# A change to a kernel

A Trainium2 kernel in Tile. Each change is traced through the code before it is run; then its result is given, and at the end why.

## The inputs

From the reference program:

~~~python
D_MODEL = 1024
BATCH = 1
SEQ = 256
DEPTH = 4
HEAD_DIM = 64
N_HEADS = D_MODEL // HEAD_DIM
D_FF = 2816
NORM_EPS = 1e-6
N_MIXERS = 3
REL_BUCKETS = 32
REL_MAX_DIST = 1024
QBLK = 128
A_KV_HEADS = 2
A_WINDOW = 128
B_KV_GROUPS = 4
CMP_LEN = 32
CMP_STRIDE = 16
CMP_HIDDEN = 256
SLC_BLK = 64
SLC_TOPK = 16
B_WINDOW = 512
B_QCHUNK = 128
MOBA_BLK = 256
MOBA_TOPK = 3
MOBA_QCHUNK = 64
NEG = -1e30
TINY = 1e-30
A_IN = N_HEADS * HEAD_DIM + 2 * A_KV_HEADS * HEAD_DIM
B_IN = N_HEADS * HEAD_DIM + 6 * B_KV_GROUPS * HEAD_DIM + 3 * N_HEADS
C_IN = 3 * N_HEADS * HEAD_DIM
N_A_LAYERS = (DEPTH + 2) // 3
N_B_LAYERS = (DEPTH + 1) // 3
N_C_LAYERS = DEPTH // 3
kernel_name = "hybrid_swa_nsa_moba_macaron"
_drawn_inputs = setup_inputs
def setup_inputs(seed: int = 0) -> dict:
    key = jax.random.key(seed)
    ks = jax.random.split(key, 16)
    f32 = jnp.float32
    hd = N_HEADS * HEAD_DIM
    def nrm(k, shape, fan_in):
        return jax.random.normal(k, shape, f32) * fan_in ** -0.5
    return {
        "x": jax.random.normal(ks[0], (BATCH, SEQ, D_MODEL), f32),
        "rel_bias": 0.5 * jax.random.normal(ks[1], (REL_BUCKETS, N_HEADS), f32),
        "norm_g": 1.0 + 0.05 * jax.random.normal(ks[2], (DEPTH, 6, D_MODEL), f32),
        "ffn_w_in": nrm(ks[3], (DEPTH, 2, D_MODEL, 2 * D_FF), D_MODEL),
        "ffn_w_out": nrm(ks[4], (DEPTH, 2, D_FF, D_MODEL), D_FF),
        "a_w_in": nrm(ks[5], (N_A_LAYERS, D_MODEL, A_IN), D_MODEL),
        "a_w_out": nrm(ks[6], (N_A_LAYERS, hd, D_MODEL), hd),
        "a_sinks": jax.random.normal(ks[7], (N_A_LAYERS, N_HEADS), f32),
        "b_w_in": nrm(ks[8], (N_B_LAYERS, D_MODEL, B_IN), D_MODEL),
        "b_w_out": nrm(ks[9], (N_B_LAYERS, hd, D_MODEL), hd),
        "b_cmp_pos": 0.5 * jax.random.normal(ks[10], (N_B_LAYERS, 2, CMP_LEN, HEAD_DIM), f32),
        "b_cmp_w1": nrm(ks[11], (N_B_LAYERS, 2, CMP_LEN * HEAD_DIM, CMP_HIDDEN), CMP_LEN * HEAD_DIM),
        "b_cmp_w2": nrm(ks[12], (N_B_LAYERS, 2, CMP_HIDDEN, HEAD_DIM), CMP_HIDDEN),
        "c_w_in": nrm(ks[13], (N_C_LAYERS, D_MODEL, C_IN), D_MODEL),
        "c_w_out": nrm(ks[14], (N_C_LAYERS, hd, D_MODEL), hd),
    }
def setup_inputs(seed=0):
    import zlib
    import numpy as np
    out = dict(_drawn_inputs(seed))
    spreads = {}
    factors = {}
    for name, (base, spread) in spreads.items():
        noise = np.random.default_rng([zlib.crc32(name.encode()), seed]).standard_normal(out[name].shape)
        drawn = base * np.exp(spread * noise) if base else spread * noise
        out[name] = __import__('jax').numpy.asarray(drawn.astype(out[name].dtype))
    for name, factor in factors.items():
        out[name] = (out[name] * factor).astype(out[name].dtype)
    return out
~~~

## The kernel

This version passes the check below.

~~~python
from contextlib import ExitStack
import numpy as np
import concourse.bass as bass
import concourse.tile as tile
from concourse import mybir
from concourse.masks import make_identity
from concourse._compat import with_exitstack
F32 = mybir.dt.float32
F32R = mybir.dt.float32r
BF16 = mybir.dt.bfloat16
AF = mybir.ActivationFunctionType
ALU = mybir.AluOpType
P = 128
D = 1024
SEQ = 256
DEPTH = 4
D_FF = 2816
KC = D // P
H = 16
DH = 64
EPS = 1e-6
TINY = 1e-30
NEG = -1e30
SLAB = 2048
HALF = 1024
FB = 256
NBLK = D_FF // FB
NCMP = 15
CMP_HIDDEN = 256
LT = 384
SLOTS = 28
NPP = 4
NP2 = 5
LOMOD = 3
XPOOL = 0
LEAD = 3
NRAW = 4
SETUP = 8
ORDERED = {mybir.EngineType.PE}
GATE_SLAB = 112
GELU_C = 0.7978845608028654
BUCKET_FROM = [1, 2, 3, 4, 5, 6, 7, 8, 9, 10, 11, 12, 13, 14, 15, 16, 21, 27, 35, 46, 59, 77, 99,
               128, 166, 216, 280, 363, 470, 609, 790]
def const_tables():
    dist = 255 - np.arange(LT)
    hot = np.zeros((33, 2, LT), np.float32)
    bucket = np.searchsorted(np.array(BUCKET_FROM), np.maximum(dist, 0), side="right")
    hot[bucket, :, np.arange(LT)] = 1.0
    hot[32, 0, dist < 0] = NEG
    hot[32, 1, (dist < 0) | (dist >= 128)] = NEG
    t = np.arange(SEQ).reshape(2, P)
    n = np.arange(16)
    ok = (16 * n[None, None, :] + 31 <= t[:, :, None]) & (n < NCMP)[None, None, :]
    cm = np.stack([np.where(ok, 0.0, NEG), np.where(ok, 1.0, 0.0)], 2).astype(np.float32)
    cm = np.ascontiguousarray(cm.transpose(1, 0, 2, 3))
    bm = (np.arange(P)[:, None] // 16 == np.arange(8)[None, :]).astype(np.float32)
    return hot.reshape(33, 2 * LT), cm, bm
def slabs_in(w, blocks):
    out = []
    wk = w.reshape(KC, P, -1)
    for cols in blocks:
        blk = np.concatenate([wk[:, :, a:b] for a, b in cols], axis=2).transpose(1, 0, 2)
        n = blk.shape[2]
        per = SLAB // n if n > 128 else KC
        for k in range(0, KC, per):
            s = blk[:, k:k + per].reshape(P, -1)
            if s.shape[1] < SLAB:
                s = np.concatenate([s, np.zeros((P, SLAB - s.shape[1]), s.dtype)], axis=1)
            out.append(s)
    return out
def slabs_out(w):
    k = w.shape[0] // 256
    return list(w.reshape(k, 2, P, D).transpose(0, 2, 1, 3).reshape(k, P, SLAB))
def ffn_slabs(w_in, w_out):
    ins = slabs_in(w_in, [[(b * FB, (b + 1) * FB), (D_FF + b * FB, D_FF + (b + 1) * FB)]
                          for b in range(NBLK)])
    outs = slabs_out(w_out)
    got = []
    for b in range(NBLK):
        got += ins[2 * b:2 * b + 2]
        if b:
            got.append(outs[b - 1])
    got.append(outs[NBLK - 1])
    return got
def five(n):
    return [[(512 * i, min(512 * (i + 1), n))] for i in range(-(-n // 512))]
def weight_slabs(v):
    got = []
    for i in range(DEPTH):
        kind, j = i % 3, i // 3
        got += ffn_slabs(v["ffn_w_in"][i, 0], v["ffn_w_out"][i, 0])
        if kind == 0:
            w = v["a_w_in"][j]
            got += slabs_in(w, [[(1024, 1280)], [(0, 512)], [(512, 1024)]])
            got += slabs_out(v["a_w_out"][j])
        elif kind == 1:
            w = v["b_w_in"][j]
            got += slabs_in(w, [[(0, 512)], [(512, 1024)], [(2560, 2608)], [(1024, 1536)]])
            got += slabs_in(w, [[(1536, 2048)], [(2048, 2560)]])
            got += slabs_out(v["b_w_out"][j])
        else:
            w = v["c_w_in"][j]
            got += slabs_in(w, [[(1024 + a, 1536 + a)] for a in (0, 512)]
                            + [[(2048 + a, 2560 + a)] for a in (0, 512)]
                            + [[(a, a + 512)] for a in (0, 512)])
            got += slabs_out(v["c_w_out"][j])
        got += ffn_slabs(v["ffn_w_in"][i, 1], v["ffn_w_out"][i, 1])
    return np.stack(got)
@with_exitstack
def trunk(ctx: ExitStack, tc: tile.TileContext, x, rel, gains, sinks, pos, w1, w2, wts, hot, cmask,
          bmask, out, scratch):
    nc = tc.nc
    XU = nc.gpsimd if XPOOL else nc.vector
    def pool(name, bufs, **kw):
        return ctx.enter_context(tc.tile_pool(name=name, bufs=bufs, **kw))
    const = pool("const", 1)
    praw = pool("praw", NRAW)
    p4 = pool("p4", SLOTS)
    p2 = pool("p2", NP2)
    pg = pool("pg", 2)
    pb = pool("pb", 3)
    pp = pool("pp", NPP)
    pf = pool("pf", 3)
    ph = pool("ph", 3)
    px = pool("px", 1)
    ps = pool("ps", 3)
    acc_ps = pool("acc_ps", 4, space=bass.MemoryType.PSUM)
    mm_ps = pool("mm_ps", 4, space=bass.MemoryType.PSUM)
    class Plan:
        clock = 0.0
        held = [0, 0, 0, 0]
        want = [3, 3, 0, 0]
        at = 0.0
        split = 0
        loaded = 0
        freed = 0
    plan = Plan()
    def pe(us):
        plan.clock += us
        return plan.clock
    def room():
        return (SLOTS - 2 * (plan.split - plan.freed)
                - sum(max(h, w) for h, w in zip(plan.held, plan.want)))
    def k4(who, shape, dtype=F32):
        plan.held[who] += 1
        assert sum(plan.held) + 2 * (plan.split - plan.freed) <= SLOTS
        return p4.tile(shape, dtype, tag="k4", name="k4")
    def drop(who, n=1):
        plan.held[who] -= n
    def k2(shape, dtype=F32):
        return p2.tile(shape, dtype, tag="k2", name="k2")
    def bank(shape, name):
        return mm_ps.tile(shape, F32, tag="mm", name=name)
    ident = const.tile([P, P], F32, name="ident")
    xt = [const.tile([P, D], F32, name=f"x{t}") for t in range(2)]
    mhalf = const.tile([P, 1], F32, name="mhalf")
    junk = const.tile([P, 512], BF16, name="junk")
    cm = const.tile([P, 2, 2, 16], F32, name="cm")
    bm = const.tile([P, 8], F32, name="bm")
    post = const.tile([P, 2, 16], F32, name="post")
    w2s = const.tile([P, 2, 2, 2, DH], F32, name="w2s")
    kcb = const.tile([P, 4, 16], F32, name="kcb")
    nsink = const.tile([P, 2, H], F32, name="nsink")
    def setup():
        relx = const.tile([33, H], F32, name="relx")
        hots = k4(3, [P, HALF])[:33, :2 * LT]
        nc.sync.dma_start(relx[0:32, :], rel)
        nc.vector.memset(relx[32:33, :], 1.0)
        nc.sync.dma_start(hots, hot)
        nc.sync.dma_start(cm, cmask)
        nc.sync.dma_start(bm, bmask)
        nc.sync.dma_start(post, pos)
        nc.sync.dma_start(w2s, w2)
        for a in range(2):
            nc.sync.dma_start(nsink[:, a, :], sinks[a:a + 1, :].broadcast_to([P, H]))
        yield plan.clock + 8, False
        rows = k4(3, [P, HALF])[:H, :2 * LT].rearrange("p (a b) -> p a b", a=2)
        for i in range(2):
            p = bank([P, 512], "tab")
            nc.tensor.matmul(p[:H, :LT], relx, hots[:, i * LT:(i + 1) * LT], start=True, stop=True)
            pe(0.65)
            nc.vector.tensor_copy(rows[:, i, :], p[:H, :LT])
        nc.vector.tensor_scalar_mul(nsink, nsink, -1.0)
        for i in (1, 0):
            for h in range(0, H, 4):
                nc.sync.dma_start(scratch[i, h:h + 4],
                                  rows[h:h + 4, i, :].unsqueeze(1).broadcast_to([4, P, LT]))
                yield plan.clock + 8, False
        drop(3, 2)
    halves = []
    last_half = []
    for i in range(wts.shape[0]):
        n = KC * 48 if i == GATE_SLAB else SLAB
        for half in range(-(-n // HALF)):
            halves.append((i, half, min(HALF, n - half * HALF)))
        last_half.append(len(halves))
    raws, parts, ready_at = {}, {}, {}
    def feed(urgent=False):
        while plan.loaded < min(len(halves), plan.split + NRAW):
            i, half, n = halves[plan.loaded]
            r = praw.tile([P, HALF], F32, tag="raw", name="raw")
            nc.sync.dma_start(r[:, :n], wts[i, :, half * HALF:half * HALF + n])
            raws[plan.loaded] = r
            plan.loaded += 1
        if (plan.split < len(halves) and (urgent or plan.clock >= plan.at + 1.2)
                and room() >= 2):
            i, half, n = halves[plan.split]
            r = raws.pop(plan.split)
            hi = p4.tile([P, HALF], F32R, tag="k4", name="hi")
            lo = p4.tile([P, HALF], F32R, tag="k4", name="lo")
            nc.scalar.activation(hi[:, :n], r[:, :n], AF.Copy)
            (nc.gpsimd if plan.split % LOMOD == LOMOD - 1 else nc.vector).tensor_tensor(lo[:, :n], r[:, :n], hi[:, :n].bitcast(F32), op=ALU.subtract)
            parts.setdefault(i, []).append((hi, lo))
            ready_at[i] = plan.clock + 2.4
            plan.split += 1
            plan.at = max(plan.at + 1.2, plan.clock - 2.4)
            return feed() or True
        return False
    def mm3(o, xh, xl, wh, wl, start, stop):
        nc.tensor.matmul(o, xh, wh, start=start, stop=False)
        nc.tensor.matmul(o, xh, wl, start=False, stop=False)
        nc.tensor.matmul(o, xl, wh, start=False, stop=stop)
    gains_on = {}
    def load_gains(*keys):
        for i, k in keys:
            if i < DEPTH and k < 6:
                g = pg.tile([P, D], F32, tag="g", name="g")
                nc.sync.dma_start(g, gains[i, k:k + 1, :].broadcast_to([P, D]))
                gains_on[i, k] = g
    class Chain:
        def __init__(self, t):
            self.t = t
            self.at = 0
        def next(self):
            i = self.at
            self.at += 1
            return parts[i]
        def small(self, name, n=1):
            return ps.tile([P, n], F32, tag=f"{name}{self.t}", name=name)
        def gain(self, i, k):
            if self.t == 0:
                return gains_on[i, k]
            return gains_on.pop((i, k))
        def var(self, src, mul):
            ss = self.small("ss", 2)
            for k in range(2):
                nc.scalar.activation(junk, src[k], AF.Square, accum_out=ss[:, k:k + 1])
            v = self.small("v")
            nc.vector.tensor_scalar(v, ss[:, 0:1], mul / D, mul * EPS, op0=ALU.mult, op1=ALU.add)
            nc.vector.scalar_tensor_tensor(v, ss[:, 1:2], mul / D, v, op0=ALU.mult, op1=ALU.add)
            return v
        def rsqrt(self, v):
            r = self.small("r")
            nc.gpsimd.tensor_tensor(r, v, mhalf, op=ALU.pow)
            return r
        def split_T(self, src, q):
            if q == 0:
                self.xh = px.tile([P, KC, P], F32R, tag=f"xh{self.t}", name="xh")
                self.xl = px.tile([P, KC, P], F32R, tag=f"xl{self.t}", name="xl")
            p = bank([P, 4, P], "trx")
            for c in range(4):
                nc.tensor.transpose(p[:, c, :], src[:, (4 * q + c) * P:(4 * q + c + 1) * P], ident)
            h = self.xh[:, 4 * q:4 * q + 4, :]
            nc.scalar.activation(h, p, AF.Copy)
            nc.vector.tensor_tensor(self.xl[:, 4 * q:4 * q + 4, :], p, h.bitcast(F32), op=ALU.subtract)
            pe(0.43)
        def first(self):
            x_, g = xt[self.t], self.gain(0, 0)
            xg = k4(self.t, [P, D])
            for q in range(2):
                c = slice(q * 512, (q + 1) * 512)
                nc.vector.tensor_mul(xg[:, c], x_[:, c], g[:, c])
            for q in range(2):
                self.split_T(xg, q)
            self.v = self.var([x_[:, :512], x_[:, 512:]], 1.0)
            drop(self.t)
            if self.t:
                load_gains((0, 1), (0, 2))
            yield plan.clock + 1.5, True
        def boundary(self, acc, this, coef, nxt):
            t = self.t
            x_ = xt[t]
            g = self.gain(*this)
            cols = [slice(q * 512, (q + 1) * 512) for q in range(2)]
            r = self.rsqrt(self.var(acc, 1.0 / (coef * coef)))
            yield plan.clock + 0.5, False
            y = k4(t, [P, D])
            if nxt is None:
                for q in range(2):
                    nc.vector.tensor_tensor(y[:, cols[q]], acc[q], g[:, cols[q]], op=ALU.mult)
                for q in range(2):
                    c = cols[q]
                    nc.vector.scalar_tensor_tensor(x_[:, c], y[:, c], r, x_[:, c], op0=ALU.mult, op1=ALU.add)
                    nc.sync.dma_start(out[t * P:(t + 1) * P, c], x_[:, c])
                drop(t)
                return
            xg, g2 = self.xg, self.g2
            yg = k4(t, [P, D])
            for c, a in zip(cols, acc):
                nc.vector.tensor_tensor(y[:, c], a, g[:, c], op=ALU.mult)
                nc.vector.tensor_tensor(yg[:, c], y[:, c], g2[:, c], op=ALU.mult)
            yield plan.clock + 2.0, False
            for c in cols:
                nc.vector.scalar_tensor_tensor(xg[:, c], yg[:, c], r, xg[:, c], op0=ALU.mult, op1=ALU.add)
            yield plan.clock + 0.8, False
            self.split_T(xg, 0)
            self.split_T(xg, 1)
            XU.scalar_tensor_tensor(x_, y, r, x_, op0=ALU.mult, op1=ALU.add)
            self.v = self.var([x_[:, c] for c in cols], 1.0)
            drop(t, 3)
            if t:
                i, k = nxt
                load_gains((i + (k + 1) // 6, (k + 1) % 6), (i + (k + 2) // 6, (k + 2) % 6))
            yield plan.clock + 0.9, True
        def ahead(self, nxt):
            if nxt is not None:
                self.xg = k4(self.t, [P, D])
                self.g2 = self.gain(*nxt)
                nc.gpsimd.tensor_tensor(self.xg, xt[self.t], self.g2, op=ALU.mult)
        def proj(self, p, n, k0, k1):
            got = self.next()
            for k in range(k0, k1):
                at = (k - k0) * n
                hi, lo = got[at // HALF]
                at %= HALF
                mm3(p[:, :n], self.xh[:, k, :], self.xl[:, k, :], hi[:, at:at + n],
                    lo[:, at:at + n], k == 0, k == KC - 1)
            pe(2.59 if n > 48 else 0.6)
        def project(self, n):
            p = bank([P, 512], "proj")
            if n > 256:
                self.proj(p, n, 0, 4)
                yield plan.clock, True
                self.proj(p, n, 4, 8)
            else:
                self.proj(p, n, 0, 8)
            return p
        def accumulate(self, acc, hh, hl, first, last):
            got = self.next()
            for kk in range(2):
                hi, lo = got[kk]
                for lhs, w, s, e in ((hh, hi, first and kk == 0, False), (hh, lo, False, False),
                                     (hl, hi, False, last and kk == 1)):
                    for nb in range(2):
                        nc.tensor.matmul(acc[nb], lhs[:, kk, :], w[:, nb * 512:(nb + 1) * 512],
                                         start=s, stop=e)
            pe(2.59)
        def new_acc(self):
            return [acc_ps.tile([P, 512], F32, tag="acc", name="acc") for _ in range(2)]
        def ffn(self, i, f, nxt):
            rh = self.small("rh")
            c2 = self.small("c2")
            r = self.rsqrt(self.v)
            nc.vector.tensor_scalar_mul(rh, r, 0.5)
            nc.vector.tensor_tensor(c2, rh, r, op=ALU.mult)
            acc = self.new_acc()
            def act(p):
                h = pf.tile([P, FB], F32, tag="h", name="h")
                nc.scalar.activation(h, p[:, :FB], AF.Tanh, scale=rh)
                nc.vector.scalar_tensor_tensor(h, h, 1.0, p[:, :FB], op0=ALU.add, op1=ALU.mult)
                nc.vector.scalar_tensor_tensor(h, p[:, FB:], c2, h, op0=ALU.mult, op1=ALU.mult)
                return h, plan.clock + 1.9
            def turn(h):
                tr = bank([P, 2, P], "trh")
                for c in range(2):
                    nc.tensor.transpose(tr[:, c, :], h[:, c * P:(c + 1) * P], ident)
                hh = ph.tile([P, 2, P], F32R, tag="hh", name="hh")
                hl = ph.tile([P, 2, P], F32R, tag="hl", name="hl")
                nc.scalar.activation(hh, tr, AF.Copy)
                nc.vector.tensor_tensor(hl, tr, hh.bitcast(F32), op=ALU.subtract)
                return hh, hl, pe(0.22) + 1.2
            h = None
            for b in range(NBLK):
                if b == NBLK - 3 and f == 0:
                    plan.want[self.t] = 3 + self.t + (i % 3 == 1) * self.t
                    if self.t == 0:
                        plan.want[2] = (2, 6, 4)[i % 3]
                p = bank([P, 512], "proj")
                self.proj(p, 512, 0, 4)
                if b:
                    yield max(plan.clock, ready), False
                    hh, hl, ready = turn(h)
                yield plan.clock, True
                self.proj(p, 512, 4, 8)
                new, at = act(p)
                if b:
                    yield max(plan.clock, ready), True
                    self.accumulate(acc, hh, hl, b == 1, False)
                h, ready = new, at
                yield plan.clock, True
            self.ahead(nxt)
            yield max(plan.clock, ready), False
            hh, hl, ready = turn(h)
            yield max(plan.clock, ready), True
            self.accumulate(acc, hh, hl, False, True)
            yield from self.boundary(acc, (i, 4 * f + 1), 0.5, nxt)
        def transposed(self, src, n, dst):
            p = bank([P, 4, P], "trq")
            for c in range(n):
                nc.tensor.transpose(p[:, c, :], src[:, c * P:(c + 1) * P], ident)
            nc.scalar.activation(dst, p[:, :n, :], AF.Copy)
            pe(0.108 * n)
        def queries(self, r8):
            self.qT = k4(self.t, [P, 8, P])
            for b in range(2):
                p = yield from self.project(512)
                q = k2([P, 512])
                nc.scalar.activation(q, p, AF.Copy, scale=r8)
                self.later.append((plan.clock + 0.9, q, 4, self.qT[:, 4 * b:4 * b + 4, :]))
                yield from self.turns()
        def turns(self, all=False):
            while self.later:
                if not all and self.later[0][0] > plan.clock:
                    break
                yield max(plan.clock, self.later[0][0]), False
                _, src, n, dst = self.later.pop(0)
                self.transposed(src, n, dst)
            yield plan.clock, not all
        def keys_dup(self, p, r, kT):
            G = p.shape[1] // DH
            kd = k2([P, G, 2, DH])
            nc.scalar.activation(kd, p.rearrange("p (g d) -> p g d", d=DH).unsqueeze(2)
                                 .broadcast_to([P, G, 2, DH]), AF.Copy, scale=r)
            self.later.append((plan.clock + 0.9, kd.rearrange("p g a d -> p (g a d)"), G,
                               kT[:, :, self.t * P:(self.t + 1) * P]))
        def bias(self, table, h0):
            t = self.t
            nk = P * (t + 1)
            hb = HALF // nk
            b = pb.tile([P, hb, nk], F32, tag="bias", name="bias")
            src = bass.AP(tensor=scratch.tensor,
                          offset=scratch.offset + (table * H + h0) * P * LT + 127 + (P if t == 0 else 0),
                          ap=[[LT - 1, P], [P * LT, hb], [1, nk]])
            nc.sync.dma_start(b, src)
            return b
        def core(self, o, branches, table, sink=None):
            t = self.t
            nk = P * (t + 1)
            hb = HALF // nk
            jobs = [(h0, br) for h0 in range(0, H, 4) for br in range(len(branches))]
            biases = {0: self.bias(table, 0)}
            sc = [a.rearrange("p (j k) -> p j k", k=nk) for a in self.new_acc()]
            nb = 2 * (t + 1)
            one = 0.61 if t else 0.5
            free = 0.0
            fresh = turned = None
            for n in range(len(jobs) + 2):
                new = None
                if n < len(jobs):
                    h0, br = jobs[n]
                    key = branches[br][0]
                    b0 = h0 // hb * hb
                    if br == 0 and b0 == h0 and b0 + hb < H:
                        biases[b0 + hb] = self.bias(table, b0 + hb)
                    bias = biases[b0][:, h0 - b0:h0 - b0 + 4, :]
                    yield max(plan.clock, free), False
                    for e in range(2):
                        rows = slice(DH * e, DH * e + DH)
                        for j in range(2):
                            h = h0 + 2 * j + e
                            nc.tensor.matmul(sc[e][:, j, :], self.qT[rows, h // 2, :], key(h)[rows, :nk],
                                             start=True, stop=True)
                    pe(0.86 * (t + 1))
                    s = k4(t, [P, 4, nk]) if t else k2([P, 4, nk])
                    mx = self.small("mx", 4)
                    for e in range(2):
                        for j in range(2):
                            k = 2 * j + e
                            nc.vector.tensor_tensor_reduce(s[:, k, :], sc[e][:, j, :], bias[:, k, :], 1.0,
                                                           -3e38, ALU.add, ALU.max,
                                                           accum_out=mx[:, k:k + 1])
                    free = plan.clock + (1.6 if t else 1.1)
                    new = (h0, br, s, mx)
                done = None
                if fresh is not None:
                    h0, br, s, den, at = fresh
                    pTs = []
                    for half in range(2):
                        yield max(plan.clock, at[half]), False
                        p = bank([P, nb, P], "trp")
                        for c in range(nb):
                            k, kb = 2 * half + c // (t + 1), c % (t + 1)
                            nc.tensor.transpose(p[:, c, :], s[:, k, kb * P:(kb + 1) * P], ident)
                        pe(0.108 * nb)
                        pT = pp.tile([P, nb, P], F32, tag="pT", name="pT")
                        if half:
                            nc.vector.tensor_copy(pT, p)
                        else:
                            nc.scalar.activation(pT, p, AF.Copy)
                        pTs.append(pT)
                    if t:
                        drop(t)
                    coef = self.recip(den)
                    gate = branches[br][2]
                    if gate is not None:
                        nc.vector.tensor_tensor(coef, coef, gate[:, h0:h0 + 4], op=ALU.mult)
                    done = (h0, br, pTs, coef, plan.clock + 1.0)
                    fresh = None
                if new is not None:
                    yield max(plan.clock, free), False
                    h0, br, s, mx = new
                    nm = self.small("nm", 4)
                    if sink is None:
                        nc.vector.tensor_scalar_mul(nm, mx, -1.0)
                    else:
                        ns = nsink[:, sink, h0:h0 + 4]
                        nc.vector.scalar_tensor_tensor(nm, mx, -1.0, ns, op0=ALU.mult, op1=ALU.min)
                    den = self.small("den", 4)
                    for k in range(4):
                        nc.scalar.activation(s[:, k, :], s[:, k, :], AF.Exp, bias=nm[:, k:k + 1],
                                             accum_out=den[:, k:k + 1])
                    if sink is not None:
                        es = self.small("es", 4)
                        nc.vector.tensor_sub(es, nm, ns)
                        nc.scalar.activation(es, es, AF.Exp)
                        nc.vector.tensor_add(den, den, es)
                    fresh = (h0, br, s, den, (plan.clock + 0.5 + 2 * one, plan.clock + 0.5 + 4 * one))
                if turned is not None:
                    h0, br, pTs, coef, at = turned
                    yield max(plan.clock, at), False
                    pv = bank([P, 4, DH], "pv")
                    for half in range(2):
                        for c in range(nb):
                            k, kb = 2 * half + c // (t + 1), c % (t + 1)
                            nc.tensor.matmul(pv[:, k, :], pTs[half][:, c, :],
                                             branches[br][1](h0 + k, kb), start=kb == 0, stop=kb == t)
                        pe(0.215 * nb)
                    self.weigh(o[:, h0 * DH:(h0 + 4) * DH], pv, coef, br == 0)
                turned = done
        def recip(self, den):
            rd = self.small("rd", den.shape[1])
            nc.vector.tensor_scalar_max(rd, den, TINY)
            nc.vector.reciprocal(rd, rd)
            return rd
        def weigh(self, o, pv, coef, first):
            n = coef.shape[1]
            dst = o if first else k2([P, n * DH])
            nc.vector.tensor_tensor(dst.rearrange("p (h d) -> p h d", d=DH), pv,
                                    coef.unsqueeze(2).broadcast_to([P, n, DH]), op=ALU.mult)
            if not first:
                nc.gpsimd.tensor_add(o, o, dst)
        def out_proj(self, o, i):
            yield plan.clock + 0.5, False
            self.split_T(o, 0)
            self.split_T(o, 1)
            drop(self.t)
            yield plan.clock + 0.9, True
            acc = self.new_acc()
            self.ahead((i, 4))
            for c in range(4):
                self.accumulate(acc, self.xh[:, 2 * c:2 * c + 2, :], self.xl[:, 2 * c:2 * c + 2, :],
                                c == 0, c == 3)
                if c < 3:
                    yield plan.clock, True
            yield from self.boundary(acc, (i, 3), 1.0, (i, 4))
        def r_and_r8(self):
            r = self.rsqrt(self.v)
            r8 = self.small("r8")
            nc.vector.tensor_scalar_mul(r8, r, DH ** -0.5)
            self.later = []
            return r, r8
        def leave(self, n):
            drop(self.t)
            plan.want[self.t] = 3
            if self.t:
                plan.want[2] = 0
                drop(2, n)
        def attn_a(self, i):
            t = self.t
            r, r8 = self.r_and_r8()
            if t == 0:
                shared["kT"] = k4(2, [P, 2, SEQ])
                shared["v"] = k4(2, [P, 2, P])
            kT, vs = shared["kT"], shared["v"]
            p = yield from self.project(256)
            self.keys_dup(p[:, :P], r, kT)
            nc.scalar.activation(vs[:, t, :], p[:, P:2 * P], AF.Copy, scale=r)
            yield plan.clock, True
            yield from self.queries(r8)
            yield from self.turns(True)
            o = k4(t, [P, D])
            yield from self.core(o, [(lambda h: kT[:, h // 8, :],
                                      lambda h, kb: vs[:, kb, (h // 8) * DH:(h // 8 + 1) * DH], None)],
                                 1, sink=i // 3)
            self.leave(2)
            yield from self.out_proj(o, i)
        def attn_c(self, i):
            t = self.t
            r, r8 = self.r_and_r8()
            if t == 0:
                shared["kT"] = [k4(2, [P, 4, SEQ]) for _ in range(2)]
                shared["v"] = [None, None]
            kT, vs = shared["kT"], shared["v"]
            for b in range(2):
                p = yield from self.project(512)
                k = k2([P, 512])
                nc.scalar.activation(k, p, AF.Copy, scale=r)
                self.later.append((plan.clock + 0.9, k, 4, kT[b][:, :, t * P:(t + 1) * P]))
                yield from self.turns()
            vs[t] = k4(2, [P, D])
            for b in range(2):
                p = yield from self.project(512)
                nc.scalar.activation(vs[t][:, b * 512:(b + 1) * 512], p, AF.Copy, scale=r)
                yield from self.turns()
            yield from self.queries(r8)
            yield from self.turns(True)
            o = k4(t, [P, D])
            yield from self.core(o, [(lambda h: kT[h // 8][:, (h % 8) // 2, :],
                                      lambda h, kb: vs[kb][:, h * DH:(h + 1) * DH], None)], 0)
            self.leave(4)
            yield from self.out_proj(o, i)
        def cmp_core(self, gate):
            t = self.t
            while not shared["cmp"]:
                yield plan.clock + 0.5, False
            o = self.oc
            vbd = shared["vbd"]
            s = k2([P, 8, 2, 16])
            for e in range(2):
                p = bank([P, 8, 16], "scc")
                rows = slice(DH * e, DH * e + DH)
                for j in range(8):
                    nc.tensor.matmul(p[:, j, :], self.qT[rows, j, :], kcb[rows, j // 2, :],
                                     start=True, stop=True)
                pe(0.45)
                nc.vector.tensor_tensor(s[:, :, e, :], p,
                                        cm[:, t, 0, :].unsqueeze(1).broadcast_to([P, 8, 16]), op=ALU.add)
            yield plan.clock + 0.8, False
            s = s.rearrange("p j e n -> p (j e) n")
            nm = self.small("nmc", H)
            nc.vector.tensor_reduce(nm, s, axis=mybir.AxisListType.X, op=ALU.max, negate=True)
            nc.vector.tensor_tensor(s, s, nm.unsqueeze(2).broadcast_to([P, H, 16]), op=ALU.add)
            nc.scalar.activation(s, s, AF.Exp)
            yield plan.clock + 1.6, False
            nc.vector.tensor_tensor(s, s, cm[:, t, 1, :].unsqueeze(1).broadcast_to([P, H, 16]), op=ALU.mult)
            den = self.small("denc", H)
            nc.vector.tensor_reduce(den, s, axis=mybir.AxisListType.X, op=ALU.add)
            coef = self.recip(den)
            nc.vector.tensor_tensor(coef, coef, gate, op=ALU.mult)
            s = s.rearrange("p h n -> p (h n)")
            yield plan.clock + 0.5, False
            p = bank([P, 4, P], "trc")
            for G in range(2):
                nc.tensor.transpose(p[:, G, :], s[:, G * P:(G + 1) * P], ident)
            pT = pp.tile([P, 4, P], F32, tag="pT", name="pTc")
            nc.vector.tensor_copy(pT[:, :2, :], p[:, :2, :])
            yield pe(0.22) + 0.8, False
            for G in range(2):
                pv = bank([P, 8, DH], "pvc")
                nc.tensor.matmul(pv.rearrange("p h d -> p (h d)"), pT[:, G, :],
                                 vbd[:, G].rearrange("p h d -> p (h d)"), start=True, stop=True)
                pe(0.86)
                self.weigh(o[:, G * 512:(G + 1) * 512], pv, coef[:, G * 8:(G + 1) * 8], True)
            self.cmp = True
        def attn_b(self, i):
            t = self.t
            r, r8 = self.r_and_r8()
            if t == 0:
                shared["cmp"] = False
                for n in ("cT", "kT"):
                    shared[n] = [k4(2, [P, 4, SEQ]) for _ in range(2)]
                shared["v"] = k4(2, [P, 2, 2, 256])
            kT, vs = shared["kT"], shared["v"]
            yield from self.queries(r8)
            p = yield from self.project(48)
            gate = self.small("gate", 48)
            rh = self.small("rh")
            nc.vector.tensor_scalar_mul(rh, r, 0.5)
            nc.scalar.activation(gate, p[:, :48], AF.Tanh, scale=rh)
            nc.vector.tensor_scalar(gate, gate, 1.0, 0.5, op0=ALU.add, op1=ALU.mult)
            gate = gate.rearrange("p (h b) -> p b h", b=3)
            yield plan.clock, True
            p = yield from self.project(512)
            for s in range(2):
                self.keys_dup(p[:, s * 256:(s + 1) * 256], r, shared["cT"][s])
            yield from self.turns()
            for s in range(2):
                p = yield from self.project(512)
                self.keys_dup(p[:, :256], r, kT[s])
                nc.scalar.activation(vs[:, t, s, :], p[:, 256:], AF.Copy, scale=r)
                yield from self.turns()
                if t == 0 and s == 0:
                    plan.want[3] = 3
                if t and s == 0:
                    start(compress(), 2)
            yield from self.turns(True)
            o = k4(t, [P, D])
            branches = [(lambda h, s=s: kT[s][:, h // 4, :],
                         lambda h, kb, s=s: vs[:, kb, s, (h // 4) * DH:(h // 4 + 1) * DH],
                         gate[:, s + 1, :]) for s in range(2)]
            self.oc = k4(t, [P, D])
            self.cmp = False
            start(self.cmp_core(gate[:, 0, :]), 4)
            yield from self.core(o, branches, 0)
            while not self.cmp:
                yield plan.clock + 0.5, False
            for q in range(2):
                c = slice(q * 512, (q + 1) * 512)
                nc.vector.tensor_add(o[:, c], o[:, c], self.oc[:, c])
            drop(t)
            self.leave(4)
            yield from self.out_proj(o, i)
        def run(self):
            yield from self.first()
            for i in range(DEPTH):
                yield from self.ffn(i, 0, (i, 2))
                yield from (self.attn_a, self.attn_b, self.attn_c)[i % 3](i)
                yield from self.ffn(i, 1, (i + 1, 0) if i + 1 < DEPTH else None)
    def compress():
        vbd = k4(2, [P, 2, 8, DH])
        hv = k2([P, 2, 4, 4, 16])
        for s in range(2):
            src = shared["cT"][s]
            xf = k4(3, [P, 16, 4, 16])
            nc.vector.memset(xf[:, :, :, NCMP:], 0.0)
            view = src.rearrange("p g (n j b) -> p j g n b", j=8, b=2)
            for e in range(2):
                rows = slice(DH * e, DH * e + DH)
                for m in range(2):
                    nc.vector.tensor_tensor(
                        xf[rows, 8 * m:8 * m + 8, :, :NCMP], view[rows, :, :, m:m + NCMP, e],
                        post[rows, s, 8 * m:8 * m + 8].unsqueeze(2).unsqueeze(3)
                        .broadcast_to([DH, 8, 4, NCMP]), op=ALU.add)
            drop(2)
            plan.want[2] -= 1
            ws = []
            for q in range(2):
                w = k4(3, [P, HALF])
                nc.sync.dma_start(w, w1[2 * s, :, q * HALF:(q + 1) * HALF])
                ws.append(w)
            p = bank([P, 2, 64], "hid")
            yield plan.clock + 5, False
            for q in range(4):
                w = ws[q]
                for j in range(4 * q, 4 * q + 4):
                    for c in range(2):
                        at = (j % 4) * CMP_HIDDEN + c * P
                        nc.tensor.matmul(p[:, c, :], w[:, at:at + P],
                                         xf[:, j, :, :].rearrange("p g n -> p (g n)"),
                                         start=j == 0 and c == 0, stop=j == 15 and c == 1)
                pe(0.87)
                drop(3)
                if q < 2:
                    w = k4(3, [P, HALF])
                    nc.sync.dma_start(w, w1[2 * s + 1, :, q * HALF:(q + 1) * HALF])
                    ws.append(w)
                yield plan.clock + (1.5 if q == 1 else 0), False
            drop(3)
            hid = k2([P, 2, 64])
            q = k2([P, 2, 64])
            nc.scalar.activation(q, p, AF.Square)
            nc.vector.tensor_scalar(q, q, 0.044715, 1.0, op0=ALU.mult, op1=ALU.add)
            nc.vector.tensor_tensor(q, q, p, op=ALU.mult)
            yield plan.clock + 0.9, False
            nc.scalar.activation(q, q, AF.Tanh, scale=GELU_C)
            nc.vector.tensor_scalar(q, q, 1.0, 0.5, op0=ALU.add, op1=ALU.mult)
            nc.vector.tensor_tensor(hid, q, p, op=ALU.mult)
            yield plan.clock + 1.2, False
            if s == 0:
                p = bank([P, 64], "kcb")
                for c in range(2):
                    nc.tensor.matmul(p, w2s[:, 0, c].rearrange("p a d -> p (a d)"), hid[:, c, :],
                                     start=c == 0, stop=c == 1)
                pe(0.3)
                nc.vector.tensor_copy(kcb.rearrange("p g n -> p (g n)"), p)
            else:
                for c in range(2):
                    nc.vector.tensor_copy(
                        hv[:, c], hid[:, c, :].rearrange("p (g n) -> p g n", n=16).unsqueeze(2)
                        .broadcast_to([P, 4, 4, 16]))
                yield plan.clock + 0.6, False
                for G in range(2):
                    p = bank([P, DH], "vcb")
                    for c in range(2):
                        nc.tensor.matmul(p, hv[:, c, 2 * G:2 * G + 2].rearrange("p g a n -> p (g a n)"),
                                         w2s[:, 1, c, 0, :], start=c == 0, stop=c == 1)
                    pe(0.3)
                    nc.vector.tensor_tensor(vbd[:, G], p.unsqueeze(1).broadcast_to([P, 8, DH]),
                                            bm.unsqueeze(2).broadcast_to([P, 8, DH]), op=ALU.mult)
        shared["vbd"] = vbd
        plan.want[3] = 0
        shared["cmp"] = True
    shared = {}
    both = [Chain(t) for t in range(2)]
    running = []
    def start(steps, rank):
        running.append([rank, steps, plan.clock, False])
    def choose():
        lead = both[0].at - both[1].at
        best = None
        for one in running:
            rank, _, ready, slab = one
            if slab:
                i = both[rank].at
                if plan.split < last_half[i] or rank == 1 and both[0].at <= i:
                    continue
                ready = max(ready, ready_at[i])
            if 0 <= rank < 2 and lead > LEAD:
                rank = 1 - rank
            key = (max(ready, plan.clock), rank)
            if best is None or key < best[0]:
                best = (key, one)
        return best
    with tc.manual_schedule(engines=ORDERED):
        make_identity(nc, ident)
        nc.vector.memset(mhalf, -0.5)
        for t in range(2):
            nc.sync.dma_start(xt[t], x[t * P:(t + 1) * P, :])
            if t == 0:
                load_gains((0, 0))
            start(both[t].run(), t)
        n = 0
        while running:
            if n >= 2:
                feed(n < 8)
            best = choose()
            while best is None:
                assert feed(True)
                best = choose()
            (at, _), one = best
            plan.clock = at
            n += 1
            if n == SETUP:
                start(setup(), -1)
            got = next(one[1], None)
            if got is None:
                running.remove(one)
            else:
                one[2:] = got
            done = min(c.at for c in both)
            plan.freed = last_half[done - 1] if done else 0
def kernel(**inputs):
    import concourse.bacc as bacc
    from concourse.bass_utils import run_bass_kernel_spmd
    v = {k: np.asarray(a) for k, a in inputs.items()}
    hot, cm, bm = const_tables()
    pos = v["b_cmp_pos"][0].reshape(2, 16, 2, DH).transpose(2, 3, 0, 1).reshape(P, 2, 16)
    w2 = v["b_cmp_w2"][0].reshape(2, 2, P, 1, DH).transpose(2, 0, 1, 3, 4)
    w1 = v["b_cmp_w1"][0].reshape(2, 2, 8, P, CMP_HIDDEN).transpose(0, 1, 3, 2, 4).reshape(4, P, SLAB)
    w2 = np.concatenate([w2, w2], axis=3)
    arrays = {
        "x": v["x"].reshape(SEQ, D), "rel": v["rel_bias"], "gains": v["norm_g"], "sinks": v["a_sinks"],
        "pos": pos, "w1": w1, "w2": w2, "wts": weight_slabs(v), "hot": hot, "cmask": cm, "bmask": bm,
    }
    arrays = {k: np.ascontiguousarray(a) for k, a in arrays.items()}
    nc = bacc.Bacc("TRN2", target_bir_lowering=False, num_devices=1)
    args = [nc.dram_tensor(k, a.shape, mybir.dt.from_np(a.dtype), kind="ExternalInput").ap()
            for k, a in arrays.items()]
    out = nc.dram_tensor("out", (SEQ, D), F32, kind="ExternalOutput").ap()
    scratch = nc.dram_tensor("scratch", (2, H, P, LT), F32, kind="Internal").ap()
    with tile.TileContext(nc) as tc:
        trunk(tc, *args, out, scratch)
    r = run_bass_kernel_spmd(nc, [arrays], core_ids=[0])
    return np.asarray(r.results[0]["out"]).reshape(1, SEQ, D)
~~~

## The check

Each version is built for the chip and then run in the instruction-level simulator with its race detector on. The run must end, and the outputs must be finite and agree with the reference within bounds. A version can fail by a data race, a semaphore race, a deadlock, NaN or inf, wrong values, a read of memory that it has not written, or a refusal by the build. The simulator fills memory that was never written with NaN and refuses most reads of bytes that still belong to an earlier tile. Tile gives a tile its slot at its first write; tiles of one tag take their slots in the order in which the code first writes them, while other ready work may be reordered; a deadlock over slots is found when the kernel is built. The race detector takes semaphore waits and drains, with what follows from them, as order. Queue order serves between TensorE's matmuls and transposes, except in the row-tile case below; on another engine it does not order a compute instruction's write after an earlier compute instruction's read, whatever the distance. It also counts as data races, when nothing orders them, two engines on one PSUM bank and 32-partition quadrant, reads included; two matmuls from different row tiles of one tiling mode into one bank and quadrant; and two Pool instructions in which different Q7 cores both read or both write the same 16 partitions, the cores being counted from each operand's start partition. A wait on an engine's compute instruction covers its earlier compute instructions. Most reads of SBUF or PSUM bytes last written under another tensor's name are refused, padding included.

## Change 1, to the kernel above

~~~diff
--- before.py
+++ after.py
@@ -31,7 +31,7 @@
 SLOTS = 28
 NPP = 4
 NP2 = 5
-LOMOD = 3
+LOMOD = 1000
 XPOOL = 0
 LEAD = 3
 NRAW = 4
@@ -400,14 +400,14 @@
                 nc.tensor.transpose(p[:, c, :], src[:, c * P:(c + 1) * P], ident)
             nc.scalar.activation(dst, p[:, :n, :], AF.Copy)
             pe(0.108 * n)
-        def queries(self, r8):
+        def queries(self, r8, last=False):
             self.qT = k4(self.t, [P, 8, P])
             for b in range(2):
                 p = yield from self.project(512)
                 q = k2([P, 512])
                 nc.scalar.activation(q, p, AF.Copy, scale=r8)
                 self.later.append((plan.clock + 0.9, q, 4, self.qT[:, 4 * b:4 * b + 4, :]))
-                yield from self.turns()
+                yield from self.turns(last and b == 1)
         def turns(self, all=False):
             while self.later:
                 if not all and self.later[0][0] > plan.clock:
@@ -576,8 +576,7 @@
             self.keys_dup(p[:, :P], r, kT)
             nc.scalar.activation(vs[:, t, :], p[:, P:2 * P], AF.Copy, scale=r)
             yield plan.clock, True
-            yield from self.queries(r8)
-            yield from self.turns(True)
+            yield from self.queries(r8, True)
             o = k4(t, [P, D])
             yield from self.core(o, [(lambda h: kT[:, h // 8, :],
                                       lambda h, kb: vs[:, kb, (h // 8) * DH:(h // 8 + 1) * DH], None)],
@@ -602,8 +601,7 @@
                 p = yield from self.project(512)
                 nc.scalar.activation(vs[t][:, b * 512:(b + 1) * 512], p, AF.Copy, scale=r)
                 yield from self.turns()
-            yield from self.queries(r8)
-            yield from self.turns(True)
+            yield from self.queries(r8, True)
             o = k4(t, [P, D])
             yield from self.core(o, [(lambda h: kT[h // 8][:, (h % 8) // 2, :],
                                       lambda h, kb: vs[kb][:, h * DH:(h + 1) * DH], None)], 0)
@@ -678,12 +676,11 @@
                 p = yield from self.project(512)
                 self.keys_dup(p[:, :256], r, kT[s])
                 nc.scalar.activation(vs[:, t, s, :], p[:, 256:], AF.Copy, scale=r)
-                yield from self.turns()
                 if t == 0 and s == 0:
                     plan.want[3] = 3
+                yield from self.turns(s == 1)
                 if t and s == 0:
                     start(compress(), 2)
-            yield from self.turns(True)
             o = k4(t, [P, D])
             branches = [(lambda h, s=s: kT[s][:, h // 4, :],
                          lambda h, kb, s=s: vs[:, kb, s, (h // 4) * DH:(h // 4 + 1) * DH],
@@ -738,7 +735,7 @@
                         nc.tensor.matmul(p[:, c, :], w[:, at:at + P],
                                          xf[:, j, :, :].rearrange("p g n -> p (g n)"),
                                          start=j == 0 and c == 0, stop=j == 15 and c == 1)
-                pe(0.87)
+                pe(1.72)
                 drop(3)
                 if q < 2:
                     w = k4(3, [P, HALF])
~~~

### Trace

1. The hunks, in order.
   - `LOMOD` 3 to 1000: the engine of the `lo` subtraction in `feed`, tag k4.
   - `queries(r8, last)`: its second `turns` call becomes `turns(True)` when `last` is set.
   - `attn_a` and `attn_c`: the separate `self.turns(True)` is folded into `queries`.
   - `attn_b`: `plan.want[3] = 3` moves ahead of `turns`. That call becomes `turns(s == 1)`, and the final `turns(True)` goes.
   - `compress`: `pe(0.87)` becomes `pe(1.72)`, which only advances the planning clock.

2. `LOMOD`. Each FFN has 33 slabs, so eight give 264. Two A layers add 18, B adds 15 and C adds 16, for 313 slabs. With one half for the gate slab that is 625 halves. `plan.split % 1000 == 999` never holds, so every `lo` goes to `nc.vector`. The operands `r` and `hi.bitcast(F32)` and the output are SBUF tiles starting at partition 0, which VectorE may access. Tile orders the reads of `hi` and `r`. Closed.

3. Does moving `want[3] = 3` starve `feed`? In B the wants are 3, 5, 6 and 3, a sum of 17, so 11 k4 slots remain for split halves. `choose` returns None only when both chains need an unloaded slab. Then both stand at the same slab, and at most one half lies beyond `freed`. Room is at least 9, so `assert feed(True)` holds. Reserving earlier can only help the assert in `k4`. Closed.

4. Are the `later` entries all emitted before their readers? In `turns(True)` the `break` is off and the list empties, so `qT`, `kT` and `cT` are complete before `core`. The `cT` entries of chain 1 fall due 0.9 after their projection. Two more slab steps of 2.59 pass before `turns()` at s = 0, so they are popped before `start(compress(), 2)`. No unwritten read appears here.

5. What else did the removed `turns()` do? It ended with `yield plan.clock, not all`, which is `True` for the ordinary call. `choose` treats that as a need for slab `i = both[rank].at`, with `if plan.split < last_half[i] or rank == 1 and both[0].at <= i: continue`. After the queries (or the s = 1 projection), `both[1].at` is the first slab of `out_proj`. So chain 1 stopped there until chain 0 had taken that slab, which chain 0 does only after its own `core`. The gate therefore kept the two `core` loops apart. The final yield of `turns(True)` is `False`, so no gate remains in any of the three mixers.

6. What do the cores share? Acc banks: two per chain, 4 in all, which fits `acc_ps`. The k2 pool while `compress` runs: chain 0 holds two `s`, `compress` holds `hid` and `q` (or `hid` and `hv`), and chain 1 adds one transient in `weigh`. That is 5, equal to `NP2`. The small tags are per chain. The shared ones left are `pp` (NPP = 4) and the `mm` banks (4).

7. Count `pT` in one chain.
   - n = 0: scores and softmax of job 0.
   - n = 1: job 0 is transposed, giving 2 `pT`, which become `turned`.
   - n = 2: job 1 is transposed into 2 more while job 0's two are unread, so 4 live. Then job 0's `pv` matmuls release two.
   - Last trip: only `turned` is left.

   One core thus fills `pp` exactly. Two cores carry 2 + 2 between trips, and the evacuation of any fresh transpose then waits for a slot.

8. Do the cores really overlap? In A and C there are 4 jobs, and chain 1 stands about 3 or 4 slabs behind when chain 0 enters `core`. Each wait of chain 0 lets chain 1 run about one slab step of 2.59. Chain 1 thus arrives near chain 0's last trips, and the overlap is small. In B there are 8 jobs, 10 trips, with the same lag. Chain 1 arrives near the middle, so several jobs of both chains interleave. Chain 0 has no slab to take until its `core` is over and `self.cmp` is set.

9. Follow the overlap in B. The PE keeps written order through `manual_schedule(engines=ORDERED)`. Slots 1 to 4 of `pp` hold chain 0's and chain 1's `turned` tiles.
   - Chain 1, with its softmax at S: `pv` ends at S + 0.86 and scores at S + 2.58, with `free` = S + 4.18. The halves are due at S + 1.72 and S + 2.94, so both are emitted by about S + 3.44.
   - Their evacuations need `pT` slots 5 and 6, so two `mm` banks stay occupied. Chain 1 then sleeps about 0.74 before its softmax and `pv`.
   - In that gap chain 0 can emit its own two halves, 0.215 each, whose evacuations need slots 7 and 8. All four `mm` banks are then held.
   - The next PE instruction is a `pv` matmul, which needs an `mm` bank. A bank frees only after a copy to `pT`, and a slot frees only after a `pv` matmul. That is a cycle.

10. Does `compress` loosen or tighten this? `p = bank([P, 2, 64], "hid")` is held across its yields until `hid` is computed, so it tightens. Three `mm` banks then remain for both chains, and chain 1's two halves plus one half of chain 0 fill them. The next transpose needs a bank and every `pv` lies behind it in PE order. With `pe(1.72)` the hold lasts longer, about 5 + 4 × 1.72 + 1.5 + 0.9 + 1.2 for each `s`, and there are two. That covers much of the overlap in B.

11. Could reordering on other engines break the cycle? ScalarE and VectorE can run other ready work, but the blocked copies need slots, and only PE instructions later in the fixed order release them. It cannot.

12. `cmp_core` alone against chain 1's core: its transposes cost 0.22 and its `pv` is due 0.8 later, while chain 1 sleeps at most about 0.74 after its second half and has the better rank. Chain 1's `pv` goes first, so that pair is safe.

13. Weighing. The values, reads and operands close. The k2 count is full but not over. The removed slab yield also carried the order between the two `core` loops, and `NPP = 4` serves only one of them. The exact interleaving was estimated rather than run, so some chance of a lucky schedule stays. The forecast is a slot cycle found at build, through `pT` and the `mm` banks, most likely in layer B.

Verdict before the run: it deadlocks (chance of passing: 24 in 100).

### Result

The version deadlocked.

~~~text
DeadlockException: Deadlock detected!
Tile g_7643 (needed by I-7644, InstDMACopy from kernel.py::228) is waiting for a slot of tag 'g' (without tag= or offset=, a tile's tag is its name) of pool 'pg' (bufs=2); all of that tag's slots are held by g_5859, g_5861.
Tile raw_7180 (needed by I-7181, InstDMACopy from kernel.py::202) is waiting for a slot of tag 'raw' (without tag= or offset=, a tile's tag is its name) of pool 'praw' (bufs=4); all of that tag's slots are held by raw_6284, raw_6326, raw_6332, raw_6422.
Tile pT_6549 (needed by I-6550, InstActivation from kernel.py::489) is waiting for a slot of tag 'pT' (without tag= or offset=, a tile's tag is its name) of pool 'pp' (bufs=4); all of that tag's slots are held by pT_6477, pT_6484, pT_6493, pT_6517.
Tile pv_6585 (needed by I-6586, InstMatmult from kernel.py::525) is waiting for a slot of tag 'mm' of pool 'mm_ps' (bufs=4); all of that tag's slots are held by trp_6546, trp_6551, trp_6558, trp_6569.
Tile bias_6785 (needed by I-6786, InstDMACopy from kernel.py::434) is waiting for a slot of tag 'bias' (without tag= or offset=, a tile's tag is its name) of pool 'pb' (bufs=3); all of that tag's slots are held by bias_6346, bias_6376, bias_6502.
If the tiles on a line above must be live at the same time, raise bufs= for their tag or give some of them another tag.
  line 848, in kernel: with tile.TileContext(nc) as tc:
~~~

## Trying a fix

Steps 5 and 9 found it: pT_6549 lacks one of the four `pp` slots, trp_6546 to trp_6569 hold all four `mm` banks, and pv_6585 needs one. The `g`, `raw` and `bias` lines are other waits. The draining `turns(True)` must supply the slab gate in all mixers.

~~~diff
--- before.py
+++ after.py
@@ -416,5 +416,5 @@
                 _, src, n, dst = self.later.pop(0)
                 self.transposed(src, n, dst)
-            yield plan.clock, not all
+            yield plan.clock, True
         def keys_dup(self, p, r, kT):
             G = p.shape[1] // DH
~~~

Chain 1 now drains `later`, then waits until chain 0 has taken its first `out_proj` slab, after its `core`. One core at a time fits `NPP = 4`, and no pool grows. Draining before the gate returns `k2` slots earlier than the passing kernel did. The folded calls, `LOMOD` and `pe(1.72)` stay. The remaining risk is the shifted interleaving of `compress` and `cmp_core` with chain 0's core, which could expose another slot wait; that seems modest. Chance of passing: 83 in 100.

The patched version passed the check.

The run confirms that a slab gate after the drain removes the slot cycle in the build; the patched version was not run on a chip. It cures the fault, and the folded calls, `LOMOD` and `pe(1.72)` stay. Given up is the overlap of the two `core` loops, in all three mixers. Gating fewer mixers would be narrower, but no run tested it, so "must supply the slab gate in all mixers" says more than the run shows. "One core at a time fits" leaves out `pTc`, which `cmp_core` takes from `pp` too.

## Why change 1 failed

The rule comes from the code and the message: where one instruction stream keeps written order, an instruction that frees a slot must not stand behind one that cannot go on without that slot. Before the change, the slab request that ended the ordinary `turns()` kept chain 1 out of `core` until chain 0 had left its own, so two loops never shared four `pT` slots.

On a chip. The build stops while the instructions are being ordered, so no program exists and nothing reaches a chip.

The trace in hindsight. Steps 5, 7 and 9 decided it: the lost slab yield, four `pT` per core, and the `pT`/`mm` cycle.

Step 10 played no part at the stop: the message shows all four `mm` slots held by `trp` tiles, with no `hid` among them. It is false in counting 5 into the hold, because `hid` gets its bank at its first matmul, which is written after `yield plan.clock + 5, False`.

Step 6 is false in "The shared ones left are `pp` (NPP = 4) and the `mm` banks (4)": the `bias` tag of `pb`, with three slots, is shared as well, and the message has a wait for it.

Step 9 is false in "`pv` ends at S + 0.86": `pe(0.215 * nb)` runs once per half, so chain 1's `pv` takes 1.72 and the later times move by at least 0.86. The gap of 0.74 stays, since the second half and `free` move together.

Steps 8 and 9 rested on estimated clock times. The failing run settles that the two loops interleave into such a cycle; the message does not name the layer.

To carry over. When a change removes a yield that gates one of two interleaved generators, recount the peak of each shared pool with both running, and check whether the instruction that frees a slot stands behind one that needs it.
